# A change to a kernel

A Trainium2 kernel in raw Bass. Each change is traced through the code before it is run; then its result is given, and at the end why.

## The inputs

From the reference program:

~~~python
D_MODEL = 1024
BATCH = 1
SEQ = 512
DEPTH = 1
ATTN_HEADS = 8
ATTN_KV_HEADS = 2
ATTN_HEAD_DIM = 64
Q_PER_KV = ATTN_HEADS // ATTN_KV_HEADS
WINDOW = 128
ATTN_BLOCK = WINDOW
ATTN_WIDTH = ATTN_HEADS * ATTN_HEAD_DIM
KV_WIDTH = ATTN_KV_HEADS * ATTN_HEAD_DIM
HGRN_HEADS = 4
HGRN_KEY_DIM = 128
HGRN_VAL_DIM = 128
HGRN_WIDTH = HGRN_HEADS * HGRN_VAL_DIM
HGRN_KEY_WIDTH = HGRN_HEADS * HGRN_KEY_DIM
HGRN_CHUNK = 32
MIX_WIDTH = ATTN_WIDTH + HGRN_WIDTH
IN_SPLITS = [ATTN_WIDTH, KV_WIDTH, KV_WIDTH, HGRN_KEY_WIDTH, HGRN_KEY_WIDTH, HGRN_WIDTH, HGRN_WIDTH]
IN_WIDTH = sum(IN_SPLITS)
N_GROUPS = 4
EXPERTS_PER_GROUP = 8
N_EXPERTS = N_GROUPS * EXPERTS_PER_GROUP
TOP_K = 2
EXPERT_FF = D_MODEL // 4
NORM_EPS = 1e-6
NEG_INF = -1e30
CTX_LEN = 256
GRID_W = 64
SGU_WIDTH = 1024
SGU_GROUPS = 8
SGU_GROUP_DIM = SGU_WIDTH // SGU_GROUPS
CHUNK = 128
TINY_DIM = 64
ATTN_BLOCK_2 = 128
ROPE_BASE = 10000.0
NA_HEADS = 16
NA_HEAD_DIM = 32
NA_WIDTH = NA_HEADS * NA_HEAD_DIM
def setup_inputs(seed=0):
    out = dict(first_inputs(seed))
    for name, value in second_inputs(seed + 1).items():
        if name != "x":
            out[name + "_2"] = value
    return out
def setup_inputs(seed=0):
    import zlib
    import numpy as np
    out = dict(_drawn_inputs(seed))
    spreads = {}
    factors = {'ln1_pre': 2.955,
     'ln1_post': 3.207,
     'ln2_post': 13.303,
     'attn_out_norm': 3.31,
     'hgrn_lb': 8.0,
     'hgrn_out_norm': 3.701,
     'b_router_group': 8.0,
     'b_router_expert': 3.698,
     'b_in_2': 15.474,
     'sgu_ln_b_2': 82.647,
     'na_rpb_2': 29.793,
     'attn_sinks': 8.0,
     'ctx_2': 25.84,
     'b_ada_2': 3.023,
     'sgu_ln_g_2': 9.554,
     'sgu_b_s_2': 9.303,
     'c_ctx_2': 6.795,
     'tiny_w_o_2': 3.37,
     'b_router_2': 3.001}
    for name, (base, spread) in spreads.items():
        noise = np.random.default_rng([zlib.crc32(name.encode()), seed]).standard_normal(out[name].shape)
        drawn = base * np.exp(spread * noise) if base else spread * noise
        out[name] = __import__('jax').numpy.asarray(drawn.astype(out[name].dtype))
    for name, factor in factors.items():
        out[name] = (out[name] * factor).astype(out[name].dtype)
    return out
~~~

## The kernel

This version passes the check below. Parts that the changes do not touch are left out, as marked.

~~~python
import concourse.bass as bass
from concourse import mybir
from contextlib import ExitStack
F32 = mybir.dt.float32
F32R = mybir.dt.float32r
BF16 = mybir.dt.bfloat16
I32 = mybir.dt.int32
U32 = mybir.dt.uint32
ALU = mybir.AluOpType
ACT = mybir.ActivationFunctionType
AXX = mybir.AxisListType.X
EPS = 1e-6
NEG = -1e30
# ... lines 14 to 33 left out
class Stage:
# ... lines 35 to 37 left out
    def up(self, who, *key, by=1):
        self.count[who] = self.count.get(who, 0) + by
        if self.book.counting:
            assert key not in self.at, (self.name, key)
            self.at[key] = (who, self.count[who])
        assert self.at[key] == (who, self.count[who])
        return self.book.sem(f"{self.name}_{who}"), by
    def to(self, *key):
        if self.book.counting:
            return None, 0
        who, value = self.at[key]
        return self.book.sem(f"{self.name}_{who}"), value
# ... lines 50 to 52 left out
    def wait_ge(self, sem, value):
        if sem is not None and self.seen.get(id(sem), 0) < value:
            self.eng.wait_ge(sem, value)
            self.seen[id(sem)] = value
class Slot:
    def __init__(self, ring, at, ap, free, name):
        self.ring, self.at, self.ap, self.free, self.name = ring, at, ap, free, name
    def up(self):
        return self.ring.stage.up(f"slot{self.at}", *self.name, by=16)
# ... lines 62 to 71 left out
    def turn(self, stage, key, out, order=None):
        order = self.order if order is None else order
        at = order.pop(0)
        order.append(at)
        free = [st.to(*key) for st, key in self.until[at]]
        self.until[at] = [(stage, out)]
        self.table[(stage.name, key)] = at
        return Slot(self, at, self.bufs[at], free, (stage.name,) + key)
    def of(self, stage, *key):
        at = self.table.get((stage.name, key), 0) if self.book.counting else self.table[(stage.name, key)]
        return Slot(self, at, self.bufs[at], None, (stage.name,) + key)
def cut(ap, k):
    return ap.rearrange("p (a b) -> p a b", a=k)
def bc(ap, shape):
    return ap.broadcast_to(shape)
def build(nc, a, out):
    ctx = ExitStack()
    with ctx:
        book = Book(lambda name: ctx.enter_context(nc.semaphore(name)))
# ... lines 91 to 97 stand in the diff
            if at is None:
                at = top[0]
                top[0] += n
            assert at + n <= ARENA
            return A[:, at:at + n]
# ... lines 103 to 107 left out
        slots = [mem(2048) for _ in range(NS)]
        X = mem(4096)
        HT_AT = top[0]
        HT = mem(4096)
        ACC_AT = top[0]
# ... lines 113 to 118 stand in the diff
        CW = [cut(mem(256), 8) for _ in range(2)]
        ident = mem(128)
        hmask = mem(128)
        scanm = mem(512)
        vec1 = mem(88)
        vec2 = mem(134)
        sinks = mem(8)
        wr1 = mem(8 * 36)
        wr2 = mem(8 * 64)
        br1 = mem(36)
        br2 = mem(64)
        iotas = mem(8)
        rope = mem(256)
        MOD1 = mem(48)
        MOD2 = mem(96)
        MC1 = mem(8)
        MC2 = mem(16)
        small = mem(256)
        W1 = mem(128)
        M1 = mem(128)
        ltri = mem(128)
        eidx = mem(65)
        iota128 = mem(128)
        W2 = mem(256)
        ones = mem(128)
        G1 = mem(8)
        LOW = top[0] = (top[0] + 15) // 16 * 16
        x3, ht3, acc3, scr3 = (cut(v, n) for v, n in ((X, 4), (HT, 8), (ACC, 4), (SCR, 4)))
# ... lines 147 to 149 left out
        nmix, nffn, bada2, binc = vec2[:, 16:24], vec2[:, 24:32], vec2[:, 32:80], vec2[:, 80:126]
# ... lines 151 to 177 left out
        def pe_mm(pe, pairs, o, start=True, stop=True, check=False):
            for i, (l, r) in enumerate(pairs):
                z = pe.matmul(o, l, r, start=start and i == 0, stop=stop and i == len(pairs) - 1, skip_group_check=check)
            return z
# ... lines 182 to 194 left out
        def pe_turn(pe, w, st, tag, k, srcs, out, nt=4):
# ... lines 196 to 206 left out
        def act_hi(act, w, st, i, q, W, n, need=()):
# ... lines 208 to 225 left out
        def pe_feat(pe, w, st, i, q, js, W, H, n=2048):
# ... lines 227 to 239 left out
        def pe_tokm(pe, w, st, i, q, c0, c1, W, H, bias=None, n=2048):
# ... lines 241 to 271 left out
        ADA = [(a["ada1"], MOD1, bada1, 1), (a["ada2"], MOD2, bada2, 2)]
# ... lines 273 to 292 left out
        def pe_ada(pe, w, n):
# ... lines 294 to 298 left out
            for i in range(2):
                s = ring.of(ada, "w", n, i)
                w.wait_ge(*s.landed)
                wv = cut(s.ap, 8)
# ... lines 303 to 326 left out
        def dve_ada(dve, w, n):
            layer, sec, half = PAIRS[n]
            _, MOD, bias, width = ADA[layer]
# ... lines 330 to 335 left out
        def dve_spread(dve, w, st, tag, layer, sec, G, need=()):
# ... lines 337 to 414 left out
        lbm, e0, e1, lb, oml = (small[:, 16 + 4 * i:20 + 4 * i] for i in range(5))
# ... lines 416 to 548 left out
        PP = [cut(SCR[:, 0:2048], 8), cut(SCR[:, 2048:4096], 8)]
# ... lines 550 to 998 left out
        TB = [take(256) for _ in range(2)]
# ... lines 1000 to 1150 left out
        NI = [2]
# ... lines 1152 to 1215 left out
        def pe_gate_half(pe, b, X, wk, ks, s=None):
# ... lines 1217 to 1326 left out
        BX, BG, BY = [0, 1], [3, 4], [6, 7]
# ... lines 1328 to 1487 left out
        def pe_further(pe, w, x, L):
# ... lines 1489 to 1496 left out
            with pe.If(n > 0):
                with pe.Fori(0, n) as i:
# ... lines 1499 to 1505 left out
                    for q, c in ((0, c0), (1, c1)):
# ... lines 1507 to 1511 left out
                        for k in range(4 * q, 4 * q + 4):
                            if x.B == 128:
                                z = pe.matmul(psum[3], XV[:, k, :], c[:, k % 4, :], start=k == 0, stop=k == 7)
                            else:
                                for j in range(2):
                                    z = pe.matmul(psum[3][64 * j:64 * j + 64, 0:256], XV[:, k, :],
                                                  c[:, k % 4, :][:, j * 256:j * 256 + 256], start=k == 0, stop=k == 7,
                                                  tile_position=(0, 64 * j))
# ... lines 1520 to 1526 left out
                    pe.wait_ge(L.sem("w2"), i * 16 + 17)
                    pe.wait_ge(sv, i * L.KV + (LHTE + 1))
                    if x.B == 128:
                        for s in range(2):
                            for j in range(2):
                                for h in range(2):
                                    c = 64 * (s ^ h)
                                    z = pe.matmul(psum[6 + h][c:c + 64, :], T[:, j * 128 + 64 * s:j * 128 + 64 * s + 64],
                                                  c2[:, j, h * 512:h * 512 + 512], start=j == 0, stop=j == 1,
                                                  tile_position=(0, c))
                        z.then_inc(sp_, 1)
                    else:
                        for j in range(2):
                            for h in range(2):
                                z = pe.matmul(psum[6][64 * h:64 * h + 64, :], T[:, 64 * j:64 * j + 64],
                                              c2[:, j, h * 512:h * 512 + 512], start=j == 0, stop=j == 1,
                                              tile_position=(0, 64 * h))
# ... lines 1544 to 1551 left out
        def act_further(act, w, x, L):
# ... lines 1553 to 1555 left out
            sp_, sa, sv, so = L.sem("pe"), L.sem("act"), L.sem("dve"), L.sem("out")
# ... lines 1557 to 1570 left out
        def dve_further(dve, w, x, L):
# ... lines 1572 to 1575 left out
            sp_, sa, sv, so = L.sem("pe"), L.sem("act"), L.sem("dve"), L.sem("out")
# ... lines 1577 to 1668 left out
        ca = stage("ca")
# ... lines 1670 to 1694 left out
        def dve_xa(dve, w):
# ... lines 1696 to 1704 left out
            for t in range(4):
                w.wait_ge(*ca.to("rows", t))
# ... lines 1707 to 1709 left out
        def pool_xa(pool, w):
            w.wait_ge(*hg.to("gated", 3))
            w.wait_ge(*wo.to("g2", "GA"))
# ... lines 1713 to 1717 left out
        nx, nc_, l2 = stage("nx"), stage("nc"), stage("l2")
        at = LOW
        G2, G2c, S2c, S2 = take(8), take(8), take(8), take(8)
        UT = cut(take(4096), 8)
        HC_AT = at
        HC = cut(take(2048), 8)
        TT_AT = at
# ... lines 1725 to 1729 left out
        BIN_AT = at
        BIN = take(1728)
        GB = cut(SCR[:, 0:2048], 2)
        WSQ = cut(SCR[:, 2048:3072], 8)
        TWO = SCR[:, 3072:4096]
        BSR = take(1024)
        free_at = at
        PBUF = [take(768) for _ in range(3)]
        PTB = [cut(take(768), 6) for _ in range(2)]
        PTB2 = [cut(take(768), 6) for _ in range(2)]
        JUNK = take(1024)
# ... lines 1741 to 1750 stand in the diff
            act_norm(act, w, nx, x3, scr3, 4, lambda i: ca.to("x", i))
            act_norm_split(act, w, nx, HP2[0:1])
            w.wait_ge(*l2.to("ctx"))
            w.wait_ge(*nx.to("n", "T", 7))
            w.wait_ge(*nx.to("hlo", 7))
            act_norm(act, w, nc_, CXT, scr3, 2, lambda i: l2.to("ctx"))
            w.wait_ge(*nc_.to("h", 7))
            late = [(BIN[0:1, 0:1216], a["bin_row"][:, 0:1216]), (BIN[0:1, 1216:1728], a["bin_row"][:, 1216:1728]),
                    (GB[:, 0, :], row("sgu_g")), (GB[:, 1, :], row("sgu_b")), (WSQ, a["sgu_w"]), (TWO[0:64, :], a["tiny_w"]),
                    (BSR[0:1, :], a["bs_row"])]
            for i, (dst, src) in enumerate(late):
                act.dma_start(dst, src).then_inc(*l2.up("late", "late", i, by=16))
        def pe_l2(pe, w):
            pe_norm(pe, w, nx, scr3, 4, "full")
            pe_norm(pe, w, nc_, scr3, 2, "h")
# ... lines 1766 to 1771 stand in the diff
            w.wait_ge(*nx.to("Sc"))
            dve_norm_split(dve, w, nx, G2, S2, HP2)
            dve_norm_rows(dve, w, nc_, CXT, scr3, 2)
            dve_norm_cols(dve, w, nc_, G2c, S2c, HC, 2)
        w2 = stage("w2")
        win2 = a["win2"]
        SRC2 = [win2[4 + i] for i in range(4)] + [win2[8][:, 0:1536]] + [win2[i] for i in range(4)]
        SRC2 += [win2[9 + i] for i in range(6)] + [win2[15 + i // 2 + 4 * (i % 2)] for i in range(8)]
        CTX2 = (4, 11, 12, 13, 14)
        NBIAS = [BIN[0:1, 1216 + i * 256:1216 + (i + 1) * 256] for i in range(2)]
        def width2(i):
            return 1536 if i == 4 else 2048
# ... lines 1784 to 1789 stand in the diff
            sp_up(sp, w, 3)
        def sp_up(sp, w, i):
            for name, src, n in (("a", a["wupa"], 2048), ("b", a["wupb"], 1024)):
                s = ring.turn(w2, ("up", name, i), ("up", name, i, 1))
                for f in s.free:
                    w.wait_ge(*f)
                sp.dma_start(s.ap[:, 0:n], src[i]).then_inc(*s.up())
# ... lines 1797 to 1802 left out
        def pe_w2_feat(pe, w, i):
            for q in range(2):
                pe_feat(pe, w, w2, i, q, (0, 1), W2S, HP2).then_inc(*w2.up("pe", "mm", i, q))
        def pe_w2_tokm(pe, w, i, m, bias):
            for q in range(2):
                pe_tokm(pe, w, w2, i, q, 0, m, W2S, HP2, bias, width2(i)).then_inc(*w2.up("pe", "mm", i, q))
        def pe_ctx_tokm(pe, w, i, c0, c1, bias):
            s = ring.of(w2, "w", i)
            w.wait_ge(*s.landed)
            wv = cut(s.ap[:, 0:width2(i)], 8)
            b = banks.turn(w2, ("cv", i), ("cvout", i))
# ... lines 1814 to 1816 left out
            for tt in range(2):
                z = pe_mm(pe, [(HC[:, k, tt * 128:(tt + 1) * 128], wv[:, k, c0:c1]) for k in range(8)] + [(ones[0:1, :], bias)],
                          b.ap[:, tt * m:(tt + 1) * m])
            z.then_inc(*w2.up("pe", "ctx", i))
        def pe_ctx_feat(pe, w, i):
            s = ring.of(w2, "w", i)
            w.wait_ge(*s.landed)
            wv = cut(s.ap, 8)
            for j in range(2):
# ... lines 1826 to 1828 left out
                pe_mm(pe, [(wv[:, k, j * 128:(j + 1) * 128], HC[:, k, :]) for k in range(8)], b.ap[:, 0:256]).then_inc(
                    *w2.up("pe", *(("ctx", i) if j else ("ctx0", i))))
        def pe_v(pe, w):
            w.wait_ge(*nx.to("hlo", 7))
            w.wait_ge(*nc_.to("h", 7))
            w.wait_ge(*l2.to(*L2))
# ... lines 1835 to 1839 left out
            wv = cut(s.ap[:, 0:1536], 8)
# ... lines 1841 to 1843 left out
            pe_mm(pe, [(wv[:, k, 64:128], HC[:, k, :]) for k in range(8)], b.ap[0:64, 0:256]).then_inc(*w2.up("pe", "ctx0", 4))
            pe_ctx_tokm(pe, w, 4, 128, 192, BIN[0:1, 1152:1216])
        def act_v(act, w):
# ... lines 1847 to 1849 left out
            for i in range(5):
                act_hi2(act, w, i + 1)
                if i < 4:
                    w.wait_ge(*w2.to("mm", i, 1))
# ... lines 1854 to 1872 left out
        def dve_rope(dve, w):
            cs = rope[:, 0:128].rearrange("p (t a i) -> p t a i", t=4, a=2)
# ... lines 1875 to 1895 left out
        s1, mu, s2, r2 = (small[:, 4 * i:4 * i + 4] for i in range(4))
# ... lines 1897 to 1937 left out
        stat = [small[:, 64 + 4 * i:68 + 4 * i] for i in range(3)]
        WST = JUNK
        TS, TT_, TO_ = [0, 1, 2, 3], [4, 5, 6], [7]
# ... lines 1941 to 1957 left out
        def pe_ta(pe, w):
# ... lines 1959 to 1963 left out
            for i in range(6):
                if i < 4:
                    b1, b2 = banks.turn(ta, ("s1", i), ("e1", i), TS), banks.turn(ta, ("s2", i), ("e2", i), TS)
# ... lines 1967 to 1971 left out
                if 1 <= i <= 4:
                    k = i - 1
                    b1, b2 = banks.turn(ta, ("t1", k), ("pt1", k), TT_), banks.turn(ta, ("t2", k), ("pt2", k), TT_)
# ... lines 1975 to 1977 left out
                    for c in range(6):
                        bb = b1 if c < 4 else b2
# ... lines 1980 to 1997 left out
        def act_ta(act, w):
# ... lines 1999 to 2003 left out
            for i in range(5):
                if i < 4:
                    P, st = PBUF[i % 3], stat[i % 3]
# ... lines 2007 to 2014 left out
                    act.activation(P, P, ACT.Exp, bias=st[:, 1:2], accum_out=st[:, 2:3]).then_inc(*ta.up("act", "exp", i))
                if i >= 1:
# ... lines 2017 to 2020 left out
                    act.activation(PTB[k % 2][:, 0:4, :], cut(banks.of(ta, "t1", k).ap, 4), ACT.Copy).then_inc(*ta.up("act", "pt1", k))
        def dve_ta(dve, w):
# ... lines 2023 to 2025 left out
            for i in range(6):
                if i < 4:
                    P, st = PBUF[i % 3], stat[i % 3]
                    if i >= 3:
                        w.wait_ge(*ta.to("t", i - 3))
                        w.wait_ge(*ta.to("exp", i - 3))
                    w.wait_ge(*ta.to("s1", i))
                    dve.tensor_scalar(P[:, 0:512], banks.of(ta, "s1", i).ap, 0.125, None, ALU.mult).then_inc(*ta.up("dve", "e1", i))
                    w.wait_ge(*ta.to("e1", i))
                    w.wait_ge(*ta.to("e2", i))
                    dve.tensor_reduce(st[:, 0:1], P, AXX, ALU.max).then_inc(*ta.up("dve", "max", i))
                    w.wait_ge(*ta.to("max", i))
                    dve.tensor_scalar(st[:, 1:2], st[:, 0:1], -1.0, None, ALU.mult).then_inc(*ta.up("dve", "neg", i))
                if 1 <= i <= 4:
# ... lines 2040 to 2043 left out
                    dve.tensor_copy(PTB[k % 2][:, 4:6, :], cut(banks.of(ta, "t2", k).ap[:, 0:256], 2)).then_inc(*ta.up("dve", "pt2", k))
                if i >= 2:
                    k = i - 2
                    st = stat[k % 3]
                    w.wait_ge(*ta.to("exp", k))
                    dve.reciprocal(st[:, 3:4], st[:, 2:3]).then_inc(*ta.up("dve", "inv", k))
                    w.wait_ge(*ta.to("inv", k))
                    w.wait_ge(*ta.to("o", k))
                    dve.tensor_scalar(TO[:, k * 64:(k + 1) * 64], banks.of(ta, "o", k).ap[:, 0:64], st[:, 3:4], None,
# ... lines 2053 to 2055 left out
        sg = stage("sg")
        def pe_sg(pe, w):
            for g in range(8):
                b = banks.turn(sg, ("mm", g), ("oa", g))
# ... lines 2060 to 2063 left out
                cols = slice(g * 128, (g + 1) * 128)
                pe.matmul(cut(b.ap, 4), ones[0:1, :], bc(BSR[0:1, cols].unsqueeze(1), [1, 4, 128]), start=True, stop=False,
                          skip_group_check=True)
                for n in range(4):
                    pe.matmul(b.ap[:, n * 128:(n + 1) * 128], VN[:, n, cols], WST[:, cols], start=False, stop=False,
                              skip_group_check=True)
                w.wait_ge(*ta.to("totT"))
                pe.matmul(b.ap, TWO[0:64, cols], TQ[0:64, :], start=False, stop=True, skip_group_check=True).then_inc(
                    *sg.up("pe", "mm", g))
        def dve_sg(dve, w):
            w.wait_ge(*w2.to("out", 8, 1))
            for g in range(8):
                w.wait_ge(*sg.to("mm", g))
                dve.tensor_tensor(UT[:, g, :], UT[:, g, :], banks.of(sg, "mm", g).ap, ALU.mult).then_inc(*sg.up("dve", "oa", g))
        def pe_qkv(pe, w):
            for i in range(9, 13):
# ... lines 2080 to 2243 stand in the diff
                pe_w2_feat(pe, w, 16 + 2 * i)
                sa, sb = ring.of(w2, "up", "a", i), ring.of(w2, "up", "b", i)
# ... lines 2246 to 2260 stand in the diff
                    act_hi2(act, w, 17 + 2 * i)
                for j in range(2):
                    c = 2 * i + j
                    for q in range(2):
                        w.wait_ge(*w2.to("mm", 15 + 2 * i + q, 1))
                        if c:
                            w.wait_ge(*w2.to("mt", c - 1))
                        act.activation(SG[q], banks.of(w2, "f", 15 + 2 * i + q, j).ap, ACT.Sigmoid,
                                       bias=binc[:, 16 + 8 * q + c:17 + 8 * q + c]).then_inc(
                            *w2.up("act", "out", 15 + 2 * i + q, j))
        def dve_gates(dve, w):
            for i in range(4):
# ... lines 2273 to 2275 left out
                for j in range(2):
                    c = 2 * i + j
                    for q, name in ((0, "a"), (1, "b")):
                        w.wait_ge(*w2.to("out", 15 + 2 * i + q, j))
                        w.wait_ge(*w2.to("up", name, i, j))
# ... lines 2281 to 2287 stand in the diff
        def sp_v2(sp, w):
            for i in (2, 3, 4, 5):
                ring.order.append(i)
                ring.until[i] = [(w2, ("mm", 22, 1))]
            for i in range(4):
# ... lines 2293 to 2306 left out
        w2v = cut(W2, 4)
        def act_v2(act, w):
            w.wait_ge(*v2.to("r", 3, 1))
            act_norm(act, w, n3, x3, scr3, 4, lambda i: v2.to("x", 3, 1))
            w.wait_ge(*n3.to("router"))
# ... lines 2312 to 2318 stand in the diff
            w.wait_ge(*w2.to("up", "b", 3, 1))
            for i in range(4):
                for tp in range(2):
                    o = acc3[:, 2 * tp:2 * tp + 2, i * 256:(i + 1) * 256]
                    xx = x3[:, 2 * tp:2 * tp + 2, i * 256:(i + 1) * 256]
                    w.wait_ge(*v2.to("r", i, tp))
                    dve.tensor_tensor(o, cut(banks.of(v2, "r", i, tp).ap, 2),
                                      bc(GMX[:, i * 256:(i + 1) * 256].unsqueeze(1), [128, 2, 256]), ALU.mult).then_inc(
                        *v2.up("dve", "mix", i, tp))
                    w.wait_ge(*v2.to("mix", i, tp))
                    dve.tensor_tensor(xx, xx, o, ALU.add).then_inc(*v2.up("dve", "x", i, tp))
# ... lines 2330 to 2338 left out
            for t in range(4):
                dve.max(t8[:, t, :], bi[:, t, :]).then_inc(*n3.up("dve", "top", t))
                w.wait_ge(*n3.to("top", t))
# ... lines 2342 to 2347 left out
            dve.tensor_tensor(mk, mk, sc, ALU.mult).then_inc(*n3.up("dve", "scores"))
            w.wait_ge(*n3.to("scores"))
            dve.tensor_reduce(ws, mk, AXX, ALU.add).then_inc(*n3.up("dve", "total"))
            w.wait_ge(*n3.to("total"))
            dve.reciprocal(ws, ws).then_inc(*n3.up("dve", "inv"))
            w.wait_ge(*n3.to("inv"))
# ... lines 2354 to 2363 left out
        def sp_sh(sp, w):
            for q, (src, out_) in enumerate(zip(SH, (("gu", 1, 0), ("gu", 1, 1), ("d", 3, 1)))):
# ... lines 2366 to 2368 left out
                sp.dma_start(s.ap, src).then_inc(*s.up())
            ring.order.remove(s.at)
        def pe_sh_gate(pe, w, j, q):
# ... lines 2372 to 2377 left out
            wv = cut(s.ap, 8)
            pe_mm(pe, [(wv[:, k, j * 128:(j + 1) * 128], ht3[:, k, :]) for k in range(8)], b.ap).then_inc(
# ... lines 2380 to 2569 left out
            dve_na(dve, w)
            dve_gates(dve, w)
            dve_v2(dve, w)
            dve_sh(dve, w)
            dve_xb(dve, w)
# ... lines 2575 to 2581 stand in the diff
            ring.order[:] = range(NS)
            sp_first(sp, w)
            for n in range(4):
                sp_ada(sp, w, n)
            sp_win1(sp, w)
# ... lines 2587 to 2597 left out
        for st in book.stages:
# ... lines 2599 to 2601 left out
        block = ctx.enter_context(nc.Block())
# ... lines 2603 to 2617 left out
def _lay(i):
# ... lines 2619 to 2637 left out
    binc = np.concatenate([cols(bin2[0:1024]), cols(bin2[2240:3264]), cols(bin2[3776:5824]),
# ... lines 2639 to 2655 left out
    inv = (f(10000.0) ** (-np.arange(16, dtype=f) / f(16))).astype(f)
# ... lines 2657 to 2705 left out
    ck = np.arange(64)
# ... lines 2707 to 2709 left out
    nb = np.full((16, 2, 64, 16, 64), f(NEG), f)
# ... lines 2711 to 2728 left out
~~~

## The check

Each version is built for the chip and then run in the instruction-level simulator with its race detector on. The run must end, and the outputs must be finite and agree with the reference within bounds. A version can fail by a data race, a semaphore race, a deadlock, NaN or inf, wrong values, a read of memory that it has not written, or a refusal by the build. The simulator fills memory that was never written with NaN and refuses most reads of bytes that still belong to an earlier tile. The race detector takes semaphore waits and drains, with what follows from them, as order. Queue order serves between TensorE's matmuls and transposes, except in the row-tile case below; on another engine it does not order a compute instruction's write after an earlier compute instruction's read, whatever the distance. It also counts as data races, when nothing orders them, two engines on one PSUM bank and 32-partition quadrant, reads included; two matmuls from different row tiles of one tiling mode into one bank and quadrant; and two Pool instructions in which different Q7 cores both read or both write the same 16 partitions, the cores being counted from each operand's start partition. A wait on an engine's compute instruction covers its earlier compute instructions. Most reads of SBUF or PSUM bytes last written under another tensor's name are refused, padding included.

## Change 1, to the kernel above

~~~diff
--- before.py
+++ after.py
@@ -91,7 +91,8 @@
         ARENA = 53000
         A_AT = (nc.sbuf_base + 63) // 64 * 64
         A = nc.alloc_sbuf_tensor_at("arena", [128, ARENA], F32, offset=A_AT)
-        psum = [ctx.enter_context(nc.psum_tensor(f"ps{i}", [128, 512], F32))[:, :] for i in range(8)]
+        PS = ctx.enter_context(nc.psum_tensor("ps", [128, 4096], F32))[:, :]
+        psum = [PS[:, 512 * i:512 * i + 512] for i in range(8)]
         banks = Ring(book, "bank", psum)
         top = [0]
         def mem(n, at=None):
@@ -113,6 +114,7 @@
         ACC = mem(4096)
         SCR_AT = top[0]
         SCR = mem(4096)
+        GA_AT = top[0]
         GA = mem(1024)
         MSA = mem(1024)
         MS = [MSA[:, 512 * i:512 * i + 512] for i in range(2)]
@@ -1741,10 +1743,15 @@
         TO = take(256)
         NQ = cut(ACC[:, 0:2048], 4)
         NK = cut(ACC[:, 2048:4096], 4)
-        NV = cut(SCR[:, 0:2048], 4)
+        NV_AT = BIN_AT + 512
+        NV = [SCR[:, 512 * i:512 * i + 512] for i in range(4)] + [mem(512, NV_AT + 512 * i) for i in range(4)]
+        VTT = [mem(1024, free_at + 1024 * i) for i in range(2)]
+        BV = small[:, 56:60]
         NKC = cut(SCR[:, 2048:3072], 4)
         NVC = cut(SCR[:, 3072:4096], 2)
         L2 = ("late", 6)
+        RS = 32 ** -0.5
+        BQ, BK = small[:, 48:52], small[:, 52:56]
         def act_l2(act, w):
             w.wait_ge(*ca.to("x", 3))
             act.dma_start(CXT, a["ctx"].rearrange("(t p) d -> p t d", p=128)).then_inc(*l2.up("ctx", "ctx", by=16))
@@ -1766,6 +1773,8 @@
         def dve_l2(dve, w):
             dve_scale_cols(dve, w, nx, "G", 1, 1, 0, nmix, G2)
             dve_scale_cols(dve, w, nx, "Gc", 1, 1, 1, nmix, G2c)
+            dve.tensor_scalar(BQ, binc[:, 8:12], RS, None, ALU.mult).then_inc(*l2.up("dve", "bq"))
+            dve.tensor_scalar(BK, binc[:, 12:16], -1.0, None, ALU.mult).then_inc(*l2.up("dve", "bk"))
             dve.tensor_copy(S2, m2[:, 0:8, 0]).then_inc(*nx.up("dve", "S"))
             dve.tensor_copy(S2c, m2[:, 0:8, 1]).then_inc(*nx.up("dve", "Sc"))
             dve_norm_rows(dve, w, nx, x3, scr3, 4)
@@ -1784,6 +1793,8 @@
         def sp_w2(sp, w):
             ring.order[:] = [0, 1]
             for i in range(23):
+                if i == 18:
+                    sp_na(sp, w)
                 if i >= 18 and i % 2 == 0:
                     sp_up(sp, w, (i - 18) // 2)
                 sp_weight(sp, w, w2, i, SRC2[i], width2(i), ("ctx", i) if i in CTX2 else ("lo", i, 1))
@@ -2080,164 +2091,241 @@
                 pe_w2_feat(pe, w, i)
                 if i >= 11:
                     pe_ctx_feat(pe, w, i)
+                if i == 10:
+                    pe_v_bias(pe, w)
             for i in (13, 14):
-                pe_w2_tokm(pe, w, i, 256, NBIAS[i - 13])
+                pe_w2_feat(pe, w, i)
                 pe_ctx_tokm(pe, w, i, 0, 256, NBIAS[i - 13])
+            for c in range(4):
+                pe_v_turn(pe, w, c)
+        def pe_v_bias(pe, w):
+            b = banks.turn(w2, ("bv",), ("bvout",))
+            for f in b.free:
+                w.wait_ge(*f)
+            w.wait_ge(*l2.to(*L2))
+            for c in range(4):
+                z = pe.matmul(b.ap[:, c:c + 1], BIN[0:1, 1216 + 128 * c:1344 + 128 * c], ones[0:1, 0:1], start=True, stop=True)
+            z.then_inc(*w2.up("pe", "bv"))
+        def pe_v_turn(pe, w, c):
+            i, j = 13 + c // 2, c % 2
+            b0, b1 = banks.turn(w2, ("va", c), ("nva", c)), banks.turn(w2, ("vb", c), ("nvb", c))
+            for f in b0.free + b1.free:
+                w.wait_ge(*f)
+            w.wait_ge(*w2.to("out", i, j))
+            for n in range(8):
+                o = (b0, b1)[n // 4].ap[:, 128 * (n % 4):128 * (n % 4) + 128]
+                z = pe.transpose(o, VTT[c % 2][:, 128 * n:128 * n + 128], ident)
+            z.then_inc(*w2.up("pe", "vt", c))
+        def act_v_tiles(act, w, c):
+            i, j = 13 + c // 2, c % 2
+            src = rows_of(banks.of(w2, "f", i, j).ap)
+            if c == 0:
+                w.wait_ge(*sg.to("oa", 7))
+                w.wait_ge(*w2.to("bvout"))
+            if c >= 2:
+                w.wait_ge(*w2.to("vt", c - 2))
+            out = VTT[c % 2].rearrange("p (n k m) -> p n k m", n=4, k=8)
+            act.activation(out[:, 0:4:3], src.rearrange("p k (n m) -> p n k m", n=2), ACT.Identity, bias=BV[:, c:c + 1]).then_inc(
+                *w2.up("act", "vtile", c))
+            for n in (1, 2):
+                act.activation(out[:, n], window(banks.of(w2, "f", i, j).ap, n), ACT.Identity, bias=BV[:, c:c + 1]).then_inc(
+                    *w2.up("act", *(("vtile1", c) if n == 1 else ("out", i, j))))
+        def act_v_turned(act, w, c):
+            w.wait_ge(*w2.to("vt", c))
+            act.activation(cut(SCR[:, 0:2048], 4)[:, :, 128 * c:128 * c + 128], cut(banks.of(w2, "va", c).ap, 4),
+                           ACT.Copy).then_inc(*w2.up("act", "nva", c))
         def act_qkv(act, w):
             w.wait_ge(*sg.to("mm", 7))
+            w.wait_ge(*l2.to("bk"))
             for i in range(9, 15):
                 act_hi2(act, w, i + 1)
+                w.wait_ge(*w2.to("mm", i, 1))
                 if i >= 13:
+                    for j in range(2):
+                        act_v_tiles(act, w, 2 * (i - 13) + j)
                     continue
-                w.wait_ge(*w2.to("mm", i, 1))
                 for j in range(2):
                     c = (2 * (i - 9) + j) % 4
-                    col = binc[:, 8 + 2 * (i - 9) + j:9 + 2 * (i - 9) + j]
-                    act.activation((NQ if i < 11 else NK)[:, c, :], banks.of(w2, "f", i, j).ap, ACT.Identity, bias=col).then_inc(
-                        *w2.up("act", "out", i, j))
+                    if i < 11:
+                        act.activation(NQ[:, c, :].rearrange("p (j k m) -> p j k m", j=4, k=8),
+                                       rows_of(banks.of(w2, "f", i, j).ap).rearrange("p k (j m) -> p j k m", j=4), ACT.Identity, scale=RS,
+                                       bias=BQ[:, c:c + 1]).then_inc(*w2.up("act", "out", i, j))
+                    else:
+                        act.activation(NK[:, c, :], banks.of(w2, "f", i, j).ap, ACT.Identity,
+                                       bias=binc[:, 12 + c:13 + c]).then_inc(*w2.up("act", "out", i, j))
                 if i >= 11:
                     for j in range(2):
                         c = (2 * (i - 9) + j) % 4
-                        col = binc[:, 8 + 2 * (i - 9) + j:9 + 2 * (i - 9) + j]
                         w.wait_ge(*w2.to(*(("ctx", i) if j else ("ctx0", i))))
-                        act.activation(NKC[:, c, :], banks.of(w2, "ck", i, j).ap[:, 0:256], ACT.Identity, bias=col).then_inc(
+                        act.activation(NKC[:, c, :], banks.of(w2, "ck", i, j).ap[:, 0:256], ACT.Identity, scale=-1.0,
+                                       bias=BK[:, c:c + 1]).then_inc(
                             *w2.up("act", "ckout", i, j))
         def dve_qkv(dve, w):
             w.wait_ge(*sg.to("mm", 7))
             for i in range(9, 15):
                 dve_lo2(dve, w, i + 1)
+                if i == 10:
+                    w.wait_ge(*w2.to("bv"))
+                    dve.tensor_copy(BV, banks.of(w2, "bv").ap[:, 0:4]).then_inc(*w2.up("dve", "bvout"))
                 if i < 13:
                     continue
                 c = slice((i - 13) * 256, (i - 12) * 256)
-                w.wait_ge(*w2.to("mm", i, 1))
-                for tp in range(2):
-                    dve.tensor_copy(NV[:, 2 * tp:2 * tp + 2, c], cut(banks.of(w2, "t", i, tp).ap, 2)).then_inc(
-                        *w2.up("dve", "tout", i, tp))
                 w.wait_ge(*w2.to("ctx", i))
                 dve.tensor_copy(NVC[:, :, c], cut(banks.of(w2, "cv", i).ap, 2)).then_inc(*w2.up("dve", "cvout", i))
+            for c in range(4):
+                w.wait_ge(*w2.to("vt", c))
+                dve.tensor_copy(cut(mem(2048, NV_AT), 4)[:, :, 128 * c:128 * c + 128],
+                                cut(banks.of(w2, "vb", c).ap, 4)).then_inc(*w2.up("dve", "nvb", c))
         na = stage("na")
-        NB = [JUNK, BSR, GA, MSA]
-        QZ = cut(mem(2048, TT_AT), 4)
-        PT8 = PTB + PTB2 + [cut(mem(768, o + 768 * i), 6) for o in (HC_AT, BIN_AT) for i in range(2)]
+        NOFF = (0, 8, 24, 32)
+        NU = 16
+        NBB = [mem(2048, o) for o in (GA_AT, free_at + 2048, free_at + 4096)]
+        NPN = [mem(512, (free_at if i < 4 else BIN_AT - 2048) + 512 * i) for i in range(5)]
+        NPT = [mem(512, HC_AT + 512 * i) for i in range(8)]
+        NRD = [TO[:, 128 * i:128 * i + 128] for i in range(2)]
+        CMIN = [small[:, 32 + 4 * i:36 + 4 * i] for i in range(2)]
+        LEAST = [small[:, 40 + i:41 + i] for i in range(8)]
         OBT = NQ
-        NI = 64
         NS_, NT_, NO_ = [0, 1, 2, 3], [4, 5, 6], [7]
-        RS = 32 ** -0.5
-        def item(i):
-            c, t, r = i // 16, i // 4 % 4, i % 4
-            return c, t, r, 4 * c + r
-        def pool_na(pool, w):
-            w.wait_ge(*sg.to("mm", 7))
+        def rows_of(v):
+            return v.rearrange("p (k m) -> p k m", k=8)
+        def window(v, j):
+            return rows_of(v)[:, :, NOFF[j]:NOFF[j] + 32]
+        def sp_na(sp, w):
             w.wait_ge(*sg.to("oa", 7))
-            pool.memset(QZ, 0.0).then_inc(*na.up("pool", "zero"))
-            w.wait_ge(*na.to("zero"))
-            for h in range(16):
-                c, r = h // 4, h % 4
-                rs = slice(32 * r, 32 * r + 32)
-                if h >= 4:
-                    w.wait_ge(*na.to("e1", 16 * (c - 1) + 12 + r))
-                    w.wait_ge(*na.to("s2", 16 * (c - 1) + 12 + r))
-                else:
-                    w.wait_ge(*w2.to("cvout", 14))
-                    w.wait_ge(*w2.to("out", 10, 1))
-                pool.dma_start(NB[r], a["nabias"][h]).then_inc(*na.up(f"nb{r}", "nb", h, by=16))
-                pool.tensor_copy(QZ[rs, r, :], NQ[rs, c, :]).then_inc(*na.up("pool", "qz", h))
+            w.wait_ge(*ca.to("x", 3))
+            for u in range(NU):
+                c, j = u // 4, u % 4
+                if u >= 3:
+                    w.wait_ge(*na.to("least", 4 * (u - 3) + 3))
+                for r in range(8):
+                    src = a["nabias"][4 * c:4 * c + 4, 16 * j:16 * j + 16, (7 - r) * 64:(7 - r) * 64 + 512]
+                    sp.dma_start(cut(NBB[u % 3][16 * r:16 * r + 16, :], 4), src.rearrange("h q m -> q h m")).then_inc(
+                        *na.up(f"bias{u % 3}", "bias", u, r, by=16))
+        def pe_na_scores(pe, w, u):
+            c, j = u // 4, u % 4
+            q = NQ[:, c, 128 * j:128 * j + 128]
+            k = window(NK[:, c, :], j)
+            bs = [banks.turn(na, ("s", u, r), ("exp", 4 * u + r), NS_) for r in range(4)]
+            for b in bs:
+                for f in b.free:
+                    w.wait_ge(*f)
+            for r in range(4):
+                h = slice(32 * r, 32 * r + 32)
+                pe.matmul(bs[r].ap[:, 256:512], q[h], NKC[h, c, :], start=True, stop=True, tile_position=(32 * r, 0),
+                          skip_group_check=True).then_inc(*na.up("pe", "ctx", u, r))
+            for r in range(4):
+                h = slice(32 * r, 32 * r + 32)
+                pe.matmul(cut(bs[r].ap[:, 0:256], 8), q[h], k[h], start=True, stop=True, tile_position=(32 * r, 0),
+                          skip_group_check=True).then_inc(*na.up("pe", "window", u, r))
+        def pe_na_turn(pe, w, u, r):
+            i = 4 * u + r
+            b = banks.turn(na, ("t", i), ("pt", i), NT_)
+            for f in b.free:
+                w.wait_ge(*f)
+            w.wait_ge(*na.to("exp", i))
+            for t in range(4):
+                z = pe.transpose(b.ap[:, t * 128:(t + 1) * 128], NPN[i % 5][:, t * 128:(t + 1) * 128], ident)
+            z.then_inc(*na.up("pe", "t", i))
+        def pe_na_out(pe, w, u):
+            c, j = u // 4, u % 4
+            if u == 0:
+                for f in banks.turn(na, ("o",), ("out", NU - 1), NO_).free:
+                    w.wait_ge(*f)
+            if u >= 2:
+                w.wait_ge(*na.to("out", u - 2))
+            o = banks.of(na, "o").ap[:, 256 * (u % 2):256 * (u % 2) + 256]
+            for r in range(4):
+                w.wait_ge(*na.to("pt", 4 * u + r))
+            for half in range(2):
+                for t in range(4):
+                    for r in range(4):
+                        h = slice(128 * c + 32 * r, 128 * c + 32 * r + 32)
+                        v = ones[:, 0:32] if half else (NV[2 * j + t][:, h] if t < 2 else NVC[:, t - 2, h])
+                        z = pe.matmul(o[32 * r:32 * r + 32, 128 * half:128 * half + 128], v,
+                                      NPT[(4 * u + r) % 8][:, 128 * t:128 * t + 128], start=t == 0, stop=t == 3,
+                                      skip_group_check=True, tile_position=(0, 32 * r))
+            z.then_inc(*na.up("pe", "o", u))
         def pe_na(pe, w):
             NS_[:], NT_[:], NO_[:] = [0, 1, 2, 3], [4, 5, 6], [7]
             w.wait_ge(*w2.to("ckout", 12, 1))
             w.wait_ge(*w2.to("cvout", 14))
-            for i in range(NI + 3):
-                if i < NI:
-                    c, t, r, h = item(i)
-                    b1, b2 = banks.turn(na, ("s1", i), ("e1", i), NS_), banks.turn(na, ("s2", i), ("e2", i), NS_)
-                    for f in b1.free + b2.free:
-                        w.wait_ge(*f)
-                    w.wait_ge(*na.to("qz", h))
-                    q = QZ[:, r, t * 128:(t + 1) * 128]
-                    pe.matmul(b1.ap, q, NK[:, c, :], start=True, stop=True).then_inc(*na.up("pe", "s1", i))
-                    pe.matmul(b2.ap[:, 0:256], q, NKC[:, c, :], start=True, stop=True).then_inc(*na.up("pe", "s2", i))
-                if i >= 6 and (i - 6) % 4 == 0:
-                    pe_na_out(pe, w, (i - 6) // 4)
-                if 0 <= i - 2 < NI:
-                    k = i - 2
-                    b1, b2 = banks.turn(na, ("t1", k), ("pt1", k), NT_), banks.turn(na, ("t2", k), ("pt2", k), NT_)
-                    for f in b1.free + b2.free:
-                        w.wait_ge(*f)
-                    w.wait_ge(*na.to("p", k))
-                    for cc in range(6):
-                        bb = b1 if cc < 4 else b2
-                        z = pe.transpose(bb.ap[:, cc % 4 * 128:(cc % 4 + 1) * 128], PBUF[k % 3][:, cc * 128:(cc + 1) * 128], ident)
-                    z.then_inc(*na.up("pe", "t", k))
-        def pe_na_out(pe, w, m):
-            c, t = m // 4, m % 4
-            b = banks.turn(na, ("o", c), ("ob", c), NO_) if t == 0 else banks.of(na, "o", c)
-            if t == 0:
-                for f in b.free:
-                    w.wait_ge(*f)
-            w.wait_ge(*na.to("pt2", 4 * m + 3))
-            for k in range(6):
-                for r in range(4):
-                    cs = slice(128 * c + 32 * r, 128 * c + 32 * r + 32)
-                    z = pe.matmul(b.ap[32 * r:32 * r + 32, t * 128:(t + 1) * 128],
-                                  NV[:, k, cs] if k < 4 else NVC[:, k - 4, cs], PT8[(4 * m + r) % 8][:, k, :],
-                                  start=k == 0, stop=k == 5, tile_position=(0, 32 * r))
-            z.then_inc(*na.up("pe", "o", m))
+            w.wait_ge(*w2.to("nvb", 3))
+            w.wait_ge(*w2.to("nva", 3))
+            for u in range(NU + 2):
+                if 1 <= u <= NU:
+                    for r in range(3):
+                        pe_na_turn(pe, w, u - 1, r)
+                if u >= 2:
+                    pe_na_out(pe, w, u - 2)
+                if u < NU:
+                    pe_na_scores(pe, w, u)
+                if 1 <= u <= NU:
+                    pe_na_turn(pe, w, u - 1, 3)
         def act_na(act, w):
-            for i in range(NI + 3):
-                if i < NI:
-                    P, st = PBUF[i % 3], stat[i % 3]
-                    if i >= 3:
-                        w.wait_ge(*na.to("t", i - 3))
-                    w.wait_ge(*na.to("s2", i))
-                    act.activation(P[:, 512:768], banks.of(na, "s2", i).ap[:, 0:256], ACT.Copy, scale=RS).then_inc(
-                        *na.up("act", "e2", i))
-                    w.wait_ge(*na.to("neg", i))
-                    act.activation(P, P, ACT.Exp, bias=st[:, 1:2], accum_out=st[:, 2:3]).then_inc(*na.up("act", "exp", i))
-                if i >= 6 and (i - 6) % 4 == 0:
-                    act_na_out(act, w, (i - 6) // 4)
-                if 0 <= i - 2 < NI:
-                    k = i - 2
-                    w.wait_ge(*na.to("t", k))
-                    if k >= 8:
-                        w.wait_ge(*na.to("o", (k - 8) // 4))
-                    else:
-                        w.wait_ge(*w2.to("ctx", 14))
-                    T = PT8[k % 8]
-                    act.activation(T[:, 0:4, :], cut(banks.of(na, "t1", k).ap, 4), ACT.Copy).then_inc(*na.up("act", "pt1", k))
-                    act.activation(T[:, 4:6, :], cut(banks.of(na, "t2", k).ap[:, 0:256], 2), ACT.Copy).then_inc(
-                        *na.up("act", "pt2", k))
-        def act_na_out(act, w, m):
-            c, t = m // 4, m % 4
-            if t == 3:
-                w.wait_ge(*na.to("o", m))
-                w.wait_ge(*na.to("qz", 4 * c + 3))
-                act.activation(OBT[:, c, :], banks.of(na, "o", c).ap, ACT.Copy).then_inc(*na.up("act", "ob", c))
+            w.wait_ge(*w2.to("vt", 3))
+            for c in range(4):
+                act_v_turned(act, w, c)
+            for u in range(NU + 1):
+                if u:
+                    for r in range(3):
+                        act_na_turned(act, w, 4 * (u - 1) + r)
+                if u < NU:
+                    for r in range(4):
+                        i = 4 * u + r
+                        w.wait_ge(*na.to("least", i))
+                        if i >= 5:
+                            w.wait_ge(*na.to("t", i - 5))
+                        act.activation(NPN[i % 5], banks.of(na, "s", u, r).ap, ACT.Exp, scale=-1.0, bias=LEAST[i % 8]).then_inc(
+                            *na.up("act", "exp", i))
+        def act_na_turned(act, w, i):
+            w.wait_ge(*na.to("t", i))
+            if i >= 8:
+                w.wait_ge(*na.to("o", i // 4 - 2))
+            act.activation(NPT[i % 8], banks.of(na, "t", i).ap, ACT.Copy).then_inc(*na.up("act", "pt", i))
         def dve_na(dve, w):
-            for i in range(NI + 1):
-                if i < NI:
-                    c, t, r, h = item(i)
-                    P, st = PBUF[i % 3], stat[i % 3]
-                    if i >= 3:
-                        w.wait_ge(*na.to("t", i - 3))
-                    w.wait_ge(*na.to("s1", i))
-                    w.wait_ge(*na.to("nb", h))
-                    bias = NB[r][:, (7 - 2 * t) * 64:(7 - 2 * t) * 64 + 512]
-                    dve.scalar_tensor_tensor(P[:, 0:512], banks.of(na, "s1", i).ap, RS, bias, ALU.mult, ALU.add).then_inc(
-                        *na.up("dve", "e1", i))
-                    w.wait_ge(*na.to("e1", i))
-                    w.wait_ge(*na.to("e2", i))
-                    dve.tensor_reduce(st[:, 0:1], P, AXX, ALU.max).then_inc(*na.up("dve", "max", i))
-                    w.wait_ge(*na.to("max", i))
-                    dve.tensor_scalar(st[:, 1:2], st[:, 0:1], -1.0, None, ALU.mult).then_inc(*na.up("dve", "neg", i))
-                if i:
-                    k = i - 1
-                    P, st = PBUF[k % 3], stat[k % 3]
-                    w.wait_ge(*na.to("exp", k))
-                    dve.reciprocal(st[:, 3:4], st[:, 2:3]).then_inc(*na.up("dve", "inv", k))
-                    w.wait_ge(*na.to("inv", k))
-                    dve.tensor_scalar(P, P, st[:, 3:4], None, ALU.mult).then_inc(*na.up("dve", "p", k))
+            w.wait_ge(*w2.to("ctx", 14))
+            for u in range(NU + 2):
+                if u < NU:
+                    j = u % 4
+                    w.wait_ge(*na.to("ctx", u, 3))
+                    if u >= 2:
+                        w.wait_ge(*na.to("least", 4 * (u - 2) + 3))
+                    dve.tensor_reduce(CMIN[u % 2], cut(PS[:, 0:2048], 4)[:, :, 256:512], AXX, ALU.min).then_inc(
+                        *na.up("dve", "cmin", u))
+                    w.wait_ge(*na.to("cmin", u))
+                    for r in range(4):
+                        i = 4 * u + r
+                        w.wait_ge(*na.to("window", u, r))
+                        w.wait_ge(*na.to("bias", u, 7))
+                        if i >= 8:
+                            w.wait_ge(*na.to("exp", i - 8))
+                        s = cut(banks.of(na, "s", u, r).ap[:, 0:256], 8)
+                        bias = window(NBB[u % 3][:, 512 * r:512 * r + 512], j)
+                        dve.tensor_tensor_reduce(s, s, bias, -1.0, CMIN[u % 2][:, r:r + 1], ALU.add, ALU.min,
+                                                 LEAST[i % 8]).then_inc(*na.up("dve", "least", i))
+                if 1 <= u <= NU:
+                    i = 4 * (u - 1) + 3
+                    w.wait_ge(*na.to("t", i))
+                    if i >= 8:
+                        w.wait_ge(*na.to("o", i // 4 - 2))
+                    dve.tensor_copy(NPT[i % 8], banks.of(na, "t", i).ap).then_inc(*na.up("dve", "pt", i))
+                if u >= 2:
+                    dve_na_out(dve, w, u - 2)
+        def dve_na_out(dve, w, u):
+            c, j = u // 4, u % 4
+            w.wait_ge(*na.to("o", u))
+            o = banks.of(na, "o").ap[:, 256 * (u % 2):256 * (u % 2) + 256]
+            if u >= 2:
+                w.wait_ge(*na.to("out", u - 2))
+            dve.reciprocal(NRD[u % 2], o[:, 128:256]).then_inc(*na.up("dve", "inv", u))
+            w.wait_ge(*na.to("inv", u))
+            dve.tensor_tensor(OBT[:, c, 128 * j:128 * j + 128], o[:, 0:128], NRD[u % 2], ALU.mult).then_inc(
+                *na.up("dve", "out", u))
         MT = cut(SCR, 8)
         SG = [JUNK[:, 0:512], JUNK[:, 512:1024]]
+        def natural(k):
+            return OBT[:, k, :].rearrange("p (j k m) -> p k j m", j=4, k=8)
         def pe_gates(pe, w):
             for i in range(4):
                 pe_w2_feat(pe, w, 15 + 2 * i)
@@ -2246,15 +2334,15 @@
                 wa, wb = cut(sa.ap, 8), cut(sb.ap[:, 0:1024], 4)
                 for j in range(2):
                     js = slice(j * 128, (j + 1) * 128)
-                    for name, s, wv, R, n, need in (("a", sa, wa, UT, 8, sg.to("oa", 7)), ("b", sb, wb, OBT, 4, na.to("ob", 3))):
+                    for name, s, wv, R, n, need in (("a", sa, wa, lambda k: UT[:, k, :], 8, sg.to("oa", 7)), ("b", sb, wb, natural, 4, na.to("out", NU - 1))):
                         b = banks.turn(w2, ("u" + name, i, j), ("m" + name, i, j))
                         for f in b.free:
                             w.wait_ge(*f)
                         w.wait_ge(*s.landed)
                         w.wait_ge(*need)
-                        pe_mm(pe, [(wv[:, k, js], R[:, k, :]) for k in range(n)], b.ap).then_inc(*w2.up("pe", "up", name, i, j))
+                        pe_mm(pe, [(wv[:, k, js], R(k)) for k in range(n)], b.ap).then_inc(*w2.up("pe", "up", name, i, j))
         def act_gates(act, w):
-            w.wait_ge(*na.to("e1", NI - 1))
+            w.wait_ge(*na.to("least", 4 * NU - 1))
             for i in range(4):
                 act_hi2(act, w, 16 + 2 * i)
                 if i < 3:
@@ -2281,7 +2369,7 @@
                         dve.tensor_tensor(SG[q], SG[q], banks.of(w2, "u" + name, i, j).ap, ALU.mult).then_inc(
                             *w2.up("dve", "m" + name, i, j))
                     w.wait_ge(*w2.to("mb", i, j))
-                    w.wait_ge(*na.to("o", 15))
+                    w.wait_ge(*na.to("o", NU - 1))
                     dve.tensor_tensor(MT[:, c, :], SG[0], SG[1], ALU.add).then_inc(*w2.up("dve", "mt", c))
         v2, n3 = stage("v2"), stage("n3")
         GMX, GFF = (mem(1024, free_at + 1024 * n) for n in range(2))
@@ -2312,7 +2400,7 @@
             act.activation(sc, cut(banks.of(n3, "router").ap[:, 0:256], 4), ACT.Sigmoid).then_inc(*n3.up("act", "sc"))
             act_token_major(act, w, n3, H2)
         def dve_v2(dve, w):
-            w.wait_ge(*na.to("t", NI - 1))
+            w.wait_ge(*na.to("o", NU - 1))
             dve_spread(dve, w, v2, "gm", 1, 2, GMX)
             dve_spread(dve, w, v2, "gf", 1, 5, GFF)
             w.wait_ge(*v2.to("gm", "G", 1))
@@ -2575,7 +2663,6 @@
         def pool_program(pool):
             w = Waits(pool)
             pool_xa(pool, w)
-            pool_na(pool, w)
             pool_xb(pool, w)
         def sp_program(sp):
             w = Waits(sp)
~~~

### Trace

1. Hunks in order.
- PSUM becomes one tensor `PS` [128, 4096]; `psum[i]` are 512-column slices.
- `GA_AT` records the arena offset of `GA`.
- `NV` becomes 8 views (4 in `SCR[:, 0:2048]`, 4 at `NV_AT = BIN_AT + 512`); new `VTT` at `free_at`, `BV`, `BQ`, `BK` in `small[:, 48:60]`.
- `dve_l2` writes `BQ`, `BK` (semaphore `l2_dve`).
- `sp_w2` calls `sp_na` at `i == 18`.
- `pe_qkv` adds `pe_v_bias`, `pe_v_turn`; `act_qkv` adds `act_v_tiles` and a permuted, scaled `NQ` and a negated `NKC`; `dve_qkv` copies `BV` and the upper `NV`.
- Stage `na` is rewritten: 16 units, banks 0-3 scores, 4-6 transposes, 7 output; `NBB`, `NPN`, `NPT`, `NRD`, `CMIN`, `LEAST`.
- `pe_gates` reads `natural(k)`; `act_gates` and `dve_v2` wait on new keys, and `dve_gates` writes its key as `("o", NU - 1)`.
- `pool_na` is removed.

2. Shape of `PS`: 4096 × 4 B = 16 KiB per partition, all 8 banks; slice i starts at byte 2048·i, so each slice is one bank.

3. Aliases, in floats.
- `BIN` is 1728 long and `BSR` follows it, so `free_at = BIN_AT + 2752`.
- Upper `NV` covers `BIN_AT+512..2560`, over the `BIN` tail and `BSR`. Its writer waits `w2.to("vt", c)`, which on PE follows `pe_ctx_tokm` 14, `pe_v_bias` and `pe_sg`, the last readers. Closed.
- `NPN[4]` is `BIN_AT - 2048 + 2048 = BIN_AT..+512`, ending where `NV_AT` begins.
- `NPN[0..3]` cover `free_at..+2048`, the same bytes as `VTT`; `act_na` opens with `w2.to("vt", 3)`.
- `NBB[1]`, `NBB[2]` cover `free_at+2048..6144`. `PBUF`, `PTB`, `PTB2` take 2304 + 1536 + 1536 = 5376, so `JUNK` is 5376..6400 and `NBB[2]` overlaps it. `sp_na` waits `sg.to("oa", 7)`, after `WST` is last read. `act_gates` writes `SG` in `JUNK` after `na.to("least", 63)`, the last bias read. Closed.
- `NPT` covers `HC_AT..+4096`; the takes after `TT_AT` are left out, so an overlap with `BIN` cannot be tested.

4. Does `sp_na` block weight loads that `na` needs? Stage `na` needs weights up to 14, plus the `act_hi2` and `dve_lo2` calls for 15; all are issued before `i == 18`. Weights 16 and 17 wait for ring slots released by `("ctx", 14)` and `("lo", 15, 1)`, both inside the qkv functions. Bias u = 3 waits for `least` 3, u = 15 for `least` 51. No cycle in the printed lines.

5. Bias semaphore. `bias{u % 3}` gains 8 × 16 = 128 per unit, and DVE waits only for `("bias", u, 7)`: 128 for u = 0, 256 for u = 3. Unit 3's DMAs are issued after `least` 3, which follows the wait for 128, so no other increments can fill the count.

6. Score banks. With `NS_ = [0,1,2,3]` and four turns per unit, head r always gets bank r, so different row tiles write different banks. The ctx matmul `start=True` writes columns 256:512; the window matmul clears bits only, so the data stays.

7. The new `cmin` reduce against its PE neighbours. PE issues for unit u:
`pe.matmul(bs[r].ap[:, 256:512], ...).then_inc(*na.up("pe", "ctx", u, r))` for r = 0..3, then, with no wait between,
`pe.matmul(cut(bs[r].ap[:, 0:256], 8), ...).then_inc(*na.up("pe", "window", u, r))`.
DVE does `w.wait_ge(*na.to("ctx", u, 3))` and then
`dve.tensor_reduce(CMIN[u % 2], cut(PS[:, 0:2048], 4)[:, :, 256:512], ...)`.
For u = 0 the `na_pe` counts are ctx 1..4 and window 5..8. The reduce waits for 4 only. It reads banks 0-3 on all 128 partitions. The window matmuls have `q[h]` of [32, 128] as stationary, so each writes 128 partitions of bank r.
Does anything order the two? The `window` wait comes after the reduce, inside the r loop. The other wait, `least` at 4(u−2)+3, concerns an earlier unit and is absent for u = 0. `w2.to("ctx", 14)` precedes all of `na`. PE never waits on `cmin`. The Trainium skill, page "PSUM — Partial Sum Buffer", states that two engines on one bank and quadrant collide even at disjoint columns, and the check counts this pair as a data race. So at u = 0 a DVE read and four TensorE writes meet on banks 0-3 unordered, and again in every unit through 15.

8. Rest of the score path. `tensor_tensor_reduce` on bank r waits `window(u, r)`; later windows go to other banks. `Exp` on bank r waits `least` i, which follows `cmin` on DVE. The next unit's matmuls wait `exp` through `b.free`. `LEAST[i % 8]` is guarded by `exp` i−8. `NPN[i % 5]` is guarded by `t` i−5: exp 8 needs t 3, which PE issues after scores(1); that needs exp 0..3, already issued. No cycle here.

9. Bank 7. `pe_na_out(u)` writes half `u % 2` after `out` u−2; `dve_na_out(u-1)` reads the other half of the same bank. PE also waits `pt` 4u+3, a DVE copy in trip u+1 that stands before `dve_na_out(u-1)` in that trip. So out(1) on PE is unordered with `dve_na_out(0)`: a second same-bank pair, met later than step 7. Accumulation itself is sound: each quadrant finishes half 0 (t = 0..3) before half 1 starts.

10. V path. `act_v_tiles` waits `mm` i, `bvout`, `oa` 7 and, for c = 2, `vt` 0. PE issues `vt` 0 after i = 14 and needs `out(13, 0)`, which ACT has already given. Whether the bank turns for i = 14, `va` and `vb` find free banks depends on `pe_feat`, which is left out. `va` 0 is released by `nva` 0, which ACT gives only after `vt` 3; four `pe_v_turn` calls take 8 banks in ring order, `va` banks are distinct, and none is reused before `vt` 3. The freeing keys of earlier owners are `out`, `cvout` and `ckout`; `out(14, j)` needs `vt` j. With order n: f13 two banks, cv13, f14 two, cv14, then `va0`, `vb0` take the next two, `va1`, `vb1` take f13's, `va2` cv13, `vb2` f14,0 (freed by `out(14,0)`, after `vt` 0). No cycle on this count.

11. Operand legality. `out[:, 0:4:3]` is a 4-D pattern with 2 × 8 × 32 elements against a source of 2 × 8 × 32. `natural(k)` and `window` are moving operands of at most 512 columns. Each DVE op takes one PSUM tensor input. Whether `tensor_tensor_reduce` accepts these arguments, or a one-column fp32 matmul builds, the Trainium skill does not say. The layout of `nabias` is left out, so values cannot be confirmed.

12. Weighing. A refusal by the build would come first, but no printed line shows one, and no deadlock was found before stage `na`. The unordered pair of step 7 exists on every schedule from unit 0, ahead of the bank 7 pair of step 9 and of any comparison of values. The forecast is a data race on PSUM banks 0-3 between the `cmin` reduce and the window matmuls.

Verdict before the run: it fails with a data race (chance of passing: 4 in 100).

### Result

The version failed with a data race.

~~~text
PsumBankConflict: PSUM bank conflict (core 0): DVE READ(ps) and the earlier PE WRITE(ps) both use PSUM bank 0, partitions 0-31, and nothing orders them: the earlier instruction is PE instruction #4110 and engine DVE is only synchronized with PE instructions through #4109.
Prior Instruction I-4893 :  PE Matmult out=[dt.float32@ps_set:[[4096, 128], [1, 256]]] in=[dt.float32@arena_49_set+22528:[[53000, 32], [64, 8], [1, 32]], dt.float32@arena_49_set+20480:[[53000, 32], [1, 128]]] start_tensor_calc=True stop_tensor_calc=True tile_size=(32, 128) tile_position=(0, 0)  update:S[na_pe]++1
Current Instruction I-15653 : DVE TensorReduce wait:S[na_pe]>=4 out=[dt.float32@arena_49_set+33594:[[53000, 128], [1, 4]]] in=[dt.float32@ps_set+256:[[4096, 128], [512, 4], [1, 256]]] op=AluOpType.min axis=AxisListType.X  update:S[na_dve]++1
~~~

## Trying a fix

Step 7 found this fault: the message's DVE TensorReduce waits S[na_pe]>=4, the ctx count, while the earlier PE Matmult #4110 writes bank 0's window columns; DVE is synchronized only through #4109. Step 9 names the same slip on bank 7, so both waits move later.

~~~diff
--- before.py
+++ after.py
@@ -2233,6 +2233,6 @@
                 for f in banks.turn(na, ("o",), ("out", NU - 1), NO_).free:
                     w.wait_ge(*f)
-            if u >= 2:
-                w.wait_ge(*na.to("out", u - 2))
+            if u >= 1:
+                w.wait_ge(*na.to("out", u - 1))
             o = banks.of(na, "o").ap[:, 256 * (u % 2):256 * (u % 2) + 256]
             for r in range(4):
@@ -2289,5 +2289,5 @@
                 if u < NU:
                     j = u % 4
-                    w.wait_ge(*na.to("ctx", u, 3))
+                    w.wait_ge(*na.to("window", u, 3))
                     if u >= 2:
                         w.wait_ge(*na.to("least", 4 * (u - 2) + 3))
~~~

The reduce now follows all eight score matmuls, and the next scores wait for exp, which follows the reduce. On bank 7, out(u) waits for DVE out(u-1), which DVE gives in trip u+1 from PE work of trip u+1 or earlier, so no cycle appears. What remains is a fault hidden behind the first: a value error from the new layouts, or a race or alias that rests on left-out lines. That leaves a pass likelier than not. Chance of passing: 76 in 100.

The patched version passed the check.

The pass confirms that both waits complete the order on banks 0-3 and on bank 7 without a deadlock; it was not run on a chip. The bank 7 hunk was not tested alone. The patch is a cure. It gives up the overlap of the `cmin` reduce with the window matmuls, and of `pe_na_out(u)` with `dve_na_out(u-1)`. The per-head `window` waits are now redundant. No further place in the printed lines shows the slip.

## Why change 1 failed

The rule that decides is in the Trainium skill, "PSUM — Partial Sum Buffer": two engines on one bank and quadrant collide whatever the columns. Before the change, `s1` and `s2` had a bank each with one matmul, whose signal the reader awaited. Bank 7 was read once per `c`, after the last `o`, and PE reused it only after `ob`.

On a chip, by the same page, accesses that overlap in time would give status 1004 and mostly wrong reads (not run).

The trace in hindsight. Step 7 decided it, and its counts hold against the message.

Step 9's bank 7 pair was never reached by the failing run. The patched version orders it too, so no run shows it on its own.

Step 10's bank order rested on the left-out `pe_feat`, and step 3 left the `NPT` extent untested. The failing run, by reaching the simulator, settles step 11's build doubts. The patched version keeps those lines and passes, which shows no deadlock or refused read there and settles the `nabias` layout and the values, for the simulator only.

To carry over. When another engine reads columns of a PSUM bank that TensorE also writes, check every matmul into that bank and quadrant, whatever its columns: each must be ordered either before the read, as by the reader's wait, or after it, as by a wait on the read's signal or on one that follows the read.
